# A change to a kernel

A Trainium2 kernel in Tile. Each change is traced through the code before it is run; then its result is given, and at the end why.

## The inputs

From the reference program:

~~~python
D_MODEL = 1024
BATCH = 1
SEQ = 1024
DEPTH = 1
CHUNK = 64
RET_HEADS = 4
RET_DK = 128
RET_DV = 256
RET_QK_WIDTH = RET_HEADS * RET_DK
RET_V_WIDTH = RET_HEADS * RET_DV
LRU_WIDTH = 1024
LRU_BLOCKS = 4
LRU_BLOCK = LRU_WIDTH // LRU_BLOCKS
LRU_CONV = 4
LRU_C = 8.0
LRU_MIN_RAD = 0.9
LRU_MAX_RAD = 0.999
D_FF = 3 * D_MODEL
FFN_CONV = 3
ROPE_BASE = 10000.0
RMS_EPS = 1e-6
GN_EPS = 1e-6
IN_SIZES = (RET_QK_WIDTH, RET_QK_WIDTH, RET_V_WIDTH, RET_V_WIDTH,
            LRU_WIDTH, LRU_WIDTH, D_MODEL, D_MODEL)
D_IN = sum(IN_SIZES)
SPLIT_POINTS = tuple(sum(IN_SIZES[:i + 1]) for i in range(len(IN_SIZES) - 1))
kernel_name = "chunk_causal_retention_rglru_gated_hybrid"
_drawn_inputs = setup_inputs
def setup_inputs(seed: int = 0) -> dict:
    key = jax.random.key(seed)
    ks = jax.random.split(key, 24)
    def nrm(k, shape, scale):
        return jax.random.normal(k, shape, jnp.float32) * scale
    def gain(k, shape):
        return 1.0 + 0.02 * jax.random.normal(k, shape, jnp.float32)
    x = jax.random.normal(ks[0], (BATCH, SEQ, D_MODEL), jnp.float32)
    start = jax.random.randint(ks[1], (BATCH, 1), 0, 64) * CHUNK
    positions = (start + jnp.arange(SEQ)[None, :]).astype(jnp.int32)
    u = jax.random.uniform(ks[12], (DEPTH, LRU_WIDTH), jnp.float32,
                           LRU_MIN_RAD ** 2, LRU_MAX_RAD ** 2)
    a0 = jnp.sqrt(u)
    lru_lambda = jnp.log(a0) - jnp.log1p(-a0)
    return {
        "x": x,
        "positions": positions,
        "norm1_w": gain(ks[2], (DEPTH, D_MODEL)),
        "w_in": nrm(ks[3], (DEPTH, D_MODEL, D_IN), D_MODEL ** -0.5),
        "merge_gate_b": nrm(ks[4], (DEPTH, 2, D_MODEL), 0.02),
        "ret_gn_w": gain(ks[5], (DEPTH, RET_V_WIDTH)),
        "w_ret_o": nrm(ks[6], (DEPTH, RET_V_WIDTH, D_MODEL), RET_V_WIDTH ** -0.5),
        "lru_conv_w": nrm(ks[7], (DEPTH, LRU_CONV, LRU_WIDTH), LRU_CONV ** -0.5),
        "lru_conv_b": nrm(ks[8], (DEPTH, LRU_WIDTH), 0.02),
        "lru_w_r": nrm(ks[9], (DEPTH, LRU_BLOCKS, LRU_BLOCK, LRU_BLOCK), LRU_BLOCK ** -0.5),
        "lru_b_r": nrm(ks[10], (DEPTH, LRU_BLOCKS, LRU_BLOCK), 0.02),
        "lru_w_i": nrm(ks[11], (DEPTH, LRU_BLOCKS, LRU_BLOCK, LRU_BLOCK), LRU_BLOCK ** -0.5),
        "lru_b_i": nrm(ks[13], (DEPTH, LRU_BLOCKS, LRU_BLOCK), 0.02),
        "lru_lambda": lru_lambda,
        "w_lru_o": nrm(ks[14], (DEPTH, LRU_WIDTH, D_MODEL), LRU_WIDTH ** -0.5),
        "w_out": nrm(ks[15], (DEPTH, D_MODEL, D_MODEL), D_MODEL ** -0.5),
        "norm2_w": gain(ks[16], (DEPTH, D_MODEL)),
        "ffn_w_up": nrm(ks[17], (DEPTH, D_MODEL, 2 * D_FF), D_MODEL ** -0.5),
        "ffn_conv_w": nrm(ks[18], (DEPTH, FFN_CONV, D_FF), FFN_CONV ** -0.5),
        "ffn_conv_b": nrm(ks[19], (DEPTH, D_FF), 0.02),
        "ffn_w_down": nrm(ks[20], (DEPTH, D_FF, D_MODEL), D_FF ** -0.5),
        "norm_f_w": gain(ks[21], (D_MODEL,)),
    }
def setup_inputs(seed=0):
    import zlib
    import numpy as np
    out = dict(_drawn_inputs(seed))
    spreads = {}
    factors = {'norm1_w': 3.523,
     'merge_gate_b': 8.0,
     'ret_gn_w': 7.903,
     'lru_conv_b': 9.326,
     'lru_b_r': 52.314,
     'lru_b_i': 39.811,
     'norm2_w': 12.268,
     'ffn_conv_b': 17.492,
     'norm_f_w': 7.543}
    for name, (base, spread) in spreads.items():
        noise = np.random.default_rng([zlib.crc32(name.encode()), seed]).standard_normal(out[name].shape)
        drawn = base * np.exp(spread * noise) if base else spread * noise
        out[name] = __import__('jax').numpy.asarray(drawn.astype(out[name].dtype))
    for name, factor in factors.items():
        out[name] = (out[name] * factor).astype(out[name].dtype)
    return out
~~~

## The kernel

This version passes the check below. Parts that the changes do not touch are left out, as marked.

~~~python
import heapq
import math
import sys
from collections import deque
from contextlib import contextmanager
import numpy as np
import concourse.bass as bass
import concourse.tile as tile
from concourse import mybir
from concourse._compat import with_exitstack
F32 = mybir.dt.float32
F32R = mybir.dt.float32r
# ... lines 13 to 15 left out
P = 128
D = 1024
T = 1024
KT = 8
TH = 512
FF = 3072
HEADS = 4
EPS = 1e-6
_PARAMS = [
    ("norm1_w", 8), ("norm2_w", 8), ("merge_gate_b", 16), ("ret_gn_w", 8),
# ... lines 26 to 34 left out
C_INVF, C_KDEC, C_GEPS, C_MASK, C_ID = 0, 1, 5, 9, 9 + 512
NCONST = 9 + 512 + 128
def _consts():
    c = np.zeros((P, NCONST), np.float64)
    c[:, C_INVF] = np.tile((10000.0 ** (-(np.arange(64) / 64.0))).astype(np.float32), 2)
    i = np.arange(P)
    same = (i[:, None] // 64) == (i[None, :] // 64)
    cross = (i[:, None] < 64) & (i[None, :] >= 64)
    for h in range(HEADS):
# ... lines 44 to 49 left out
        c[:, C_KDEC + h] = dk * np.exp(lg * (127.0 - i))
        c[:, C_GEPS + h] = EPS * np.exp(-2.0 * lg * (i + 1.0))
    c[:, C_ID:C_ID + P] = np.eye(P)
    return c.astype(np.float32)
GAM128 = [math.exp(128 * math.log1p(-(2.0 ** (-5 - h)))) for h in range(HEADS)]
# ... lines 55 to 60 left out
def _turn_pieces(scale):
    from fractions import Fraction
    pi = Fraction(314159265358979323846264338327950288419716939937510, 10 ** 50)
    t = Fraction(scale) / (2 * pi)
# ... lines 65 to 67 left out
    for b in (12, 24, 36):
        v = Fraction(math.floor(lo * 2 ** b), 2 ** b)
        out.append(float(v))
        lo -= v
    return out
class VT:
    __slots__ = ("kind", "shape", "dt", "acc", "real", "slot", "left", "plan", "end", "name", "whole", "tracked", "w",
                 "alt")
    def __init__(self, kind, shape, dt, name):
        self.kind, self.shape, self.dt, self.name = kind, shape, dt, name
# ... lines 78 to 82 left out
        self.w = math.prod(shape[1:]) // TH if kind == "u" else 1
# ... lines 84 to 86 left out
        self.free = np.zeros(n)
# ... lines 88 to 118 left out
    def __init__(self, real, shape, tracked=True):
        self.real, self.shape, self.tracked = real, tuple(shape), tracked
# ... lines 121 to 123 left out
class Ref:
    __slots__ = ("base", "ops", "shape", "box", "dims")
    def __init__(self, base, ops=(), shape=None, box=None, dims=()):
        self.base, self.ops = base, ops
        self.shape = tuple(base.shape) if shape is None else shape
        self.box, self.dims = box, dims
    def __getitem__(self, idx):
        t = idx if isinstance(idx, tuple) else (idx,)
        t = t + (slice(None),) * (len(self.shape) - len(t))
        shape, box = [], self.box
        dims = self.dims
        if box is None:
            box, dims = tuple((0, n) for n in self.shape), tuple(range(len(self.shape)))
        box, keep = list(box), []
        for d, (n, i) in enumerate(zip(self.shape, t)):
            a, b = (i, i + 1) if not isinstance(i, slice) else i.indices(n)[:2]
            if isinstance(i, slice):
                shape.append(b - a)
            if box:
                o = box[dims[d]][0]
                box[dims[d]] = (o + a, o + b)
                if isinstance(i, slice):
                    keep.append(dims[d])
        return Ref(self.base, self.ops + (("get", idx),), tuple(shape), tuple(box), tuple(keep))
    def bitcast(self, dt):
        return Ref(self.base, self.ops + (("bitcast", dt),), self.shape, self.box, self.dims)
    def alias(self, dt):
        return Ref(self.base, self.ops + (("alias", dt),), self.shape, self.box, self.dims)
    @property
    def dt(self):
        casts = [o[1] for o in self.ops if o[0] in ("bitcast", "alias")]
# ... lines 155 to 160 stand in the diff
        a = self.base.alt if any(o[0] == "alias" for o in self.ops) else self.base.real
        for o in self.ops:
            if o[0] == "alias":
                continue
            if o[0] == "get":
                a = a[o[1]]
            elif o[0] == "bitcast":
# ... lines 168 to 173 stand in the diff
    @property
    def n(self):
        return math.prod(self.shape[1:])
    @property
    def psum(self):
        return self.base.kind in ("g", "a")
def _hit(whole, a, b):
    if whole or not a or not b:
        return True
    return all(x[0] < y[1] and y[0] < x[1] for x, y in zip(a, b))
def _covers(whole, a, b):
    if whole or not a:
        return True
    return bool(b) and all(x[0] <= y[0] and y[1] <= x[1] for x, y in zip(a, b))
class Op:
    __slots__ = ("eng", "how", "args", "kw", "occ", "lat", "pred", "succ", "allocs", "uses", "pos", "ls",
                 "start", "ready", "side", "i", "tab", "slack", "dma", "line", "floor", "hold", "bias")
TABLES = {AF.Gelu_apprx_tanh: "gelu", AF.Sigmoid: "sig", AF.Tanh: "exp", AF.Exp: "exp", AF.Sqrt: "sqrt",
          AF.Silu: "silu", AF.Sin: "silu"}
class Engine:
    def __init__(self, prog, name):
        self.prog, self.name = prog, name
    def __getattr__(self, how):
        def call(*args, **kw):
            return self.prog.add(self, how, args, kw, sys._getframe(1).f_lineno)
        return call
class Prog:
    CAP = {"u": 0, "sm": 0, "g": 0, "a": 0}
    def __init__(self):
        self.ops = []
# ... lines 204 to 206 left out
        self.after = []
        self.floor = -1e9
        self.hold = 0.0
    def add(self, eng, how, args, kw, line):
        o = Op()
        o.i, o.eng, o.how, o.args, o.kw = len(self.ops), eng.name, how, args, kw
# ... lines 213 to 215 left out
        outs, ins = [args[0]], [a for a in args[1:] if isinstance(a, Ref)]
        for k, v in kw.items():
            if isinstance(v, Ref):
                (outs if k == "accum_out" else ins).append(v)
# ... lines 220 to 222 left out
        both = [(r.base, r.box or (), w) for r, w in both if r.base.tracked]
        for b, box, w in both:
            if isinstance(b, VT) and b not in uses:
                uses.append(b)
            for q, qw, qbox in b.acc:
                if (w or qw) and _hit(b.whole, box, qbox):
                    if q.eng == "PE" and o.eng == "PE":
# ... lines 230 to 234 left out
        for b, box, w in both:
            if w:
                if b.whole and o.eng == "PE":
                    b.acc = [x for x in b.acc if x[0].eng != "PE"]
                else:
                    b.acc = [x for x in b.acc if x[0] is o or not _covers(b.whole, box, x[2])]
            b.acc.append((o, w, box))
        for q in self.after:
            pred[q.i] = max(pred.get(q.i, 0), q.lat)
        self.after = []
        o.pred, o.uses, o.succ = [(self.ops[i], l) for i, l in pred.items()], uses, []
        for q, l in o.pred:
            q.succ.append((o, l))
# ... lines 248 to 251 left out
        if o.eng == "PE":
            self.t += o.occ
        self.ops.append(o)
        return o
    def cost(self, o, how, n, outs, ins, args, kw):
        ps = any(r.psum for r in ins)
# ... lines 258 to 263 left out
        elif o.eng == "PE":
            if how == "transpose":
                o.occ, o.lat = 108, 330
            elif args[1].dt is F32R:
# ... lines 268 to 270 left out
        elif o.eng == "DVE":
            if how in ("tensor_scalar", "tensor_copy", "memset") and not ps and not any(r.psum for r in outs):
                c = n / 1.92
            elif how == "tensor_tensor_scan":
                c = 2 * n / 0.96
            elif how in ("bn_stats", "bn_aggr"):
# ... lines 277 to 284 left out
        elif o.eng == "ACT":
# ... lines 286 to 289 left out
            o.occ, o.lat = c + (52 if ps else 95) + extra, c + (195 if ps else 230) + extra
# ... lines 291 to 299 left out
    def prune(self):
        live = set()
        for o in reversed(self.ops):
            outs = [o.args[0]] + [v for k, v in o.kw.items() if k == "accum_out"]
            if o.eng == "PE" or any(isinstance(r.base, Fixed) for r in outs) or any(q.i in live for q, _ in o.succ):
                live.add(o.i)
        kept = [o for o in self.ops if o.i in live]
# ... lines 307 to 311 left out
        self.ops = kept
    def plan(self):
        ops = self.ops
        asap = [0.0] * len(ops)
        for o in ops:
            t = o.pos if o.eng == "PE" and not o.side else 0.0
# ... lines 318 to 320 left out
        left = [len(o.succ) for o in ops]
        le = [1e18] * len(ops)
        heap = []
        back = {"DVE": 1e18, "ACT": 1e18, "SP": 1e18, "POOL": 1e18}
        def push(o):
            latest = le[o.i]
            if o.eng == "PE" and not o.side:
                latest = o.pos
            else:
                if not o.succ:
                    latest = min(latest, max(asap[o.i], o.pos) + (o.slack or 6000.0))
                if any(isinstance(a, Ref) and a.psum for a in o.args[1:]):
                    latest = min(latest, max(asap[o.i], o.pos) + (o.slack or 1000.0))
                elif o.slack is not None:
                    latest = min(latest, max(asap[o.i], o.pos) + o.slack)
            heapq.heappush(heap, (-latest, -o.i))
        for o in ops:
            if not o.succ:
                push(o)
        while heap:
            latest, i = heapq.heappop(heap)
            latest, o = -latest, ops[-i]
# ... lines 343 to 376 left out
        seen, end = set(), 0.0
# ... lines 378 to 392 left out
    def forward(self, caps):
        ops = self.ops
# ... lines 395 to 401 left out
        low = min(o.ls for o in ops)
        base = min(0.0, low) - 1000.0
        nb = int((max(o.ls + o.lat for o in ops) - base) / STEP) + 50
        occ = np.zeros(nb, np.int32)
        def bin_(t):
            return min(nb - 1, max(0, int((t - base) / STEP)))
        vts = {}
        for o in ops:
# ... lines 410 to 417 left out
        free = {k: [(0.0, i) for i in range(n)] for k, n in caps.items() if k != "u"}
        places = Places(caps["u"], self.LONG)
        hold = {}
        nleft = [len(o.pred) for o in ops]
        ready = {"DVE": [], "ACT": [], "SP": [], "POOL": [], "PE": []}
        main = deque(o for o in ops if o.eng == "PE" and not o.side)
        soon = {e: [] for e in ready}
        events = []
        for o in ops:
            o.ready = o.hold
            if nleft[o.i] == 0 and not (o.eng == "PE" and not o.side):
# ... lines 429 to 462 left out
        def start(o, t):
            nonlocal dma_free, tab, slip, n
            o.start = t
            lat, oc = o.lat, o.occ
            if o.eng == "ACT" and o.tab and o.tab != tab:
                tab = o.tab
                lat += 1290
                oc += 1290
            if o.dma:
                dma_free = max(t + 700, dma_free) + o.dma / 262144 * self.TILE
                lat = max(dma_free + self.LAND - t, 2300.0)
                if o.eng == "SP" and len(lands) < self.FIRST:
                    lands.append(t + lat)
                    heapq.heappush(events, t + lat)
            clock[o.eng] = t + oc
            done = t + lat
            order.append(o)
# ... lines 480 to 501 left out
            for q, l in o.succ:
                q.ready = max(q.ready, t + l + lat - o.lat + (self.MARGIN if q.eng == "PE" and q.side else 0.0))
                nleft[q.i] -= 1
                if nleft[q.i] == 0:
                    if not (q.eng == "PE" and not q.side):
# ... lines 507 to 509 left out
            if o.eng == "PE" and not o.side:
                slip = max(slip, t - o.pos)
        total = len(ops)
        stalls = []
        idle, t = 0, 0.0
        while n < total:
# ... lines 516 to 518 left out
            if not events:
                left = [o for o in ops if o.start is None]
# ... lines 521 to 526 left out
            for e in ("PE", "ACT", "DVE", "SP", "POOL"):
                if clock[e] > t:
                    continue
                while soon[e] and soon[e][0][0] <= t:
                    _, i = heapq.heappop(soon[e])
                    heapq.heappush(ready[e], (ops[i].ls, i))
                pick, key, seen, held = None, 1e18, 0, []
                while ready[e] and seen < self.LOOK:
                    k, i = heapq.heappop(ready[e])
                    held.append((k, i))
                    if k >= key:
                        break
                    o = ops[i]
# ... lines 540 to 546 left out
                mine = main[0] if e == "PE" and main else None
# ... lines 548 to 574 left out
    def emit(self, engines, make, behind):
        at, sent = {}, []
        for o in self.order:
            if o.line not in at:
                at[o.line] = eval(compile("\n" * (o.line - 1) + "lambda f, a, k: f(*a, **k)", __file__, "eval"))
            for v in o.allocs:
                v.real = make(v)
            for r in (*o.args, *o.kw.values()):
                if isinstance(r, Ref) and any(k[0] == "alias" for k in r.ops) and r.base.alt is None:
                    r.base.alt = make(r.base, F32R)
            real = engines[o.eng]
            args = [a.ap() if isinstance(a, Ref) else a for a in o.args]
            kw = {k: a.ap() if isinstance(a, Ref) else a for k, a in o.kw.items()}
            inst = at[o.line](getattr(real, o.how), args, kw)
            if o.dma and o.eng == "SP" and len(sent) < self.FIRST:
                if len(sent) >= self.AHEAD:
                    behind(inst, sent[-self.AHEAD])
                sent.append(inst)
SMALL = (("par", (P, NPAR)), ("cst", (P, NCONST)), ("st", (P, 16)), ("nst", (P, 7, 8)), ("lt", (P, 2, 8)),
         ("state0", (P, 256)), ("state1", (P, 256)), ("bst", (P, 4, 6)),
# ... lines 595 to 601 stand in the diff
STD_U = 0
STD_W = 0
STD_RO = 0
STD_LO = 0
UNS = 1
LEAD = 3
LEADU = 4
LEADI = 4
RATE = 3.5
SLACK = 45000.0
FLOOR1 = 26000
HOLD2 = 14000.0
WARM = 8
DUM = 6
UNI = 0
UNU = 1
TSLACK = 8000.0
TEARLY = 6000.0
RELOAD = 0
RNORM = 0
X1K = 1
HALVES = 0
LATE2 = 2
SQSLACK = 40000.0
PRE = (0, 0, 4, 2)
PRE_AT = 8
PRE_STEP = 2
DOWN_AT = (5, 7, 9, 11, 13, 15)
SEQ = "g y0 h0 x0 g y1 h1 x1 g y2 h2 x2 g y3 h3 x3 g g g g"
FLAT, PAIR, QUAD = (P, 2 * TH), (P, 2, TH), (P, 2, 2, TH)
class Job:
    def __init__(self, src, op, emit, done=None, post=None, fast=True, pre=None, js=(0, 1, 2, 3), shape=FLAT,
                 fine=False, early=False, pres=None, late=False):
        self.src, self.op, self.emit, self.done, self.post = src, op, emit, done, post
        self.fast, self.pre, self.js, self.shape, self.fine, self.early, self.pres = fast, pre, js, shape, fine, early, pres
        self.late = late
def record(prog, fx):
# ... lines 639 to 646 stand in the diff
    def get(name, shape=(P, TH), dt=F32):
        return Ref(VT("u", shape, dt, name))
    def sm():
        return Ref(VT("sm", (P, P), F32, "sc"))
    def bank(kind="g"):
        return Ref(VT(kind, (P, TH), F32, kind))
    def pc(name, i):
        return par[:, PCOL[name] + i:PCOL[name] + i + 1]
    def cut(t, h):
        if h is None:
            return t
        return t[:, h] if len(t.shape) == 3 else t[:, TH * h:TH * h + TH]
    def ph(d):
        return d.rearrange("p (h c) -> p h c", h=2)
    @contextmanager
    def within(slack, side=False):
        was = prog.slack, prog.side
        prog.slack, prog.side = slack, side
        yield
        prog.slack, prog.side = was
# ... lines 667 to 672 left out
    def blocks(jb):
        raw, blk, sums = {}, {}, []
        def load(m):
            if m not in raw:
                if jb.fine:
                    raw[m] = get("wf"), get("wf")
                    for h in range(2):
                        SY.dma_start(raw[m][h], cut(jb.src(m), h))
                else:
                    raw[m] = get("wr", FLAT)
                    SY.dma_start(raw[m], jb.src(m))
            return raw[m]
        def both(a, b, t, here=False):
            hi, lo = split(t, "w", here)
            blk[a], blk[b] = (hi, lo, 0), (hi, lo, TH)
        def block(nm):
# ... lines 689 to 697 left out
            elif jb.pres is not None:
                if nm == "A22":
                    t = get("wf")
                    SY.dma_start(t, cut(jb.src(1), 1))
                    blk[nm] = *split(t, "w", True), 0
                else:
                    i = int(nm[1])
                    t = get("wr", FLAT)
                    SY.dma_start(t, jb.pres[i // 2])
                    both(nm, f"S{i + 1}", t, True)
            elif nm == "S1":
                r1, r2 = load(0), load(1)
                s = get("ws", FLAT)
                V.tensor_add(cut(s, 0), cut(r2, 0), cut(r2, 1))
                V.tensor_add(cut(s, 1), cut(s, 0), cut(r1, 0))
                sums.append(s)
                both("S1", "S2", s)
            elif nm == "S3":
                r1, r2 = load(0), load(1)
                V.tensor_add(cut(r1, 0), cut(r1, 0), cut(r2, 0))
                V.tensor_add(cut(r1, 1), cut(r1, 1), cut(sums[0], 1))
                both("S3", "S4", r1, True)
            else:
                hi, lo = split(cut(load(1), 1), "w", True)
# ... lines 722 to 724 left out
    back, count, todo = deque(), [0], []
    def advance(budget):
        budget *= max(1, len(back))
        while back and budget > 0:
            prog.floor = 60000.0
            with within(SLACK, True):
                c = next(back[0], None)
            prog.floor = -1e9
# ... lines 733 to 739 left out
    def after(jb):
        g = jb.post() if jb.post is not None else None
        if g is not None:
            back.append(g)
        count[0] += 1
        if todo and count[0] >= PRE_AT and (count[0] - PRE_AT) % PRE_STEP == 0:
            back.append(presum(*todo.pop(0)))
    def mm_std(group):
        made = [(blocks(jb), [get("ua", jb.shape), get("ub", jb.shape)]) for jb in group]
        for h in range(2):
            for jb, (block, d) in zip(group, made):
                ps = [bank(), bank()]
                for k in range(KT):
                    o = jb.op[f"B{k // 4 + 1}{h + 1}", k % 4]
                    for m in range(2):
                        hi, lo, c0 = block(f"A{m + 1}{k // 4 + 1}")
                        c = slice(c0 + 128 * (k % 4), c0 + 128 * (k % 4) + 128)
                        for i, (a, b) in enumerate(PASSES):
                            PE.matmul(ps[m], (hi, lo)[a][:, c], o[b], start=k == 0 and i == 0,
                                      stop=k == 7 and i == 2)
                        if jb.fine and h == 0 and k == 0 and m == 0:
                            prog.side = None
                            for _ in range(DUM):
                                PE.matmul(warm[1][:, 0:P], warm[0], warm[0], start=True, stop=True)
                            prog.side = False
                    if k % 2 == 1:
                        advance(RATE)
                for m in range(2):
                    with within(3000.0):
                        jb.emit(m, h, ps[m], d[m], 1.0)
                        if h == 1 and jb.done is not None:
                            jb.done(m, d[m])
                if h == 1:
                    after(jb)
    def mm_fast(jb):
        block = blocks(jb)
        d = [get("ua", jb.shape), get("ub", jb.shape)]
        X, Y, Z = bank(), bank(), bank()
        def prod(ps, an, bn, first):
            hi, lo, c0 = block(an)
            n = 0
            for j in jb.js:
                c = slice(c0 + 128 * j, c0 + 128 * j + 128)
                o = jb.op[bn, j]
                for a, b in PASSES:
                    PE.matmul(ps, (hi, lo)[a][:, c], o[b], start=first and n == 0, stop=n == 11,
# ... lines 786 to 788 left out
        def keep(ps, m, h, scale=1.0):
            with within(1200.0):
                S.activation(cut(d[m], h), ps, AF.Copy, scale=scale)
        def total(ps, m, h):
            u = cut(d[m], h)
            with within(1200.0):
                (V.tensor_sub if m else V.tensor_add)(u, u, ps)
# ... lines 796 to 800 left out
        with within(1200.0):
            S.activation(Y, X, AF.Copy)
# ... lines 803 to 823 left out
        with within(3000.0):
            jb.emit(1, 1, cut(d[1], 1), d[1], 1.0)
# ... lines 826 to 831 left out
        with within(3000.0):
            jb.emit(0, 1, cut(d[0], 1), d[0], 1.0)
# ... lines 834 to 925 left out
    def operand(op, fetch, names, here=True):
# ... lines 927 to 931 left out
    def tsets(op, fetch, own=False):
        for jp in range(2):
            b11, b12, b21, b22 = (fetch(n, jp) for n in ("B11", "B12", "B21", "B22"))
            t1, t2 = get("ts", PAIR), get("ts", PAIR)
# ... lines 936 to 944 left out
    def rows_of(r, side, slack=1000.0):
        one = sm()
        V.memset(one, 1.0)
        for h in range(2):
            with within(slack, side):
                ps = bank()
# ... lines 951 to 957 left out
        S.activation(hi, t, AF.Copy, scale=w)
# ... lines 959 to 963 left out
    def start_transposed():
# ... lines 965 to 983 left out
        for h in range(0 if UNI else 2):
            for k in range(KT):
                t = q[k // 2][:, k % 2, h]
                SY.dma_start(t, xt[h, k])
                h1u[f"B{k // 4 + 1}{h + 1}", k % 4] = scaled_split(t, pc("norm1_w", k), "h")
        prog.floor = FLOOR1
        for t in range(8):
            b = get("xs", FLAT)
# ... lines 992 to 1002 left out
        prog.floor = -1e9
# ... lines 1004 to 1024 left out
    def rotary_tables():
        MAGIC = 12582912.0
        pi = get("pos", (P, TH), I32)
# ... lines 1028 to 1030 left out
        ang, m, a, f, r = (get("rot") for _ in range(5))
        V.tensor_copy(ang, pi)
        V.tensor_scalar(ang, ang, cst[:, C_INVF:C_INVF + 1], None, ALU.mult)
        def rnd(dst, src, scale=1.0):
            V.tensor_scalar(dst, src, scale, MAGIC, ALU.mult, ALU.add)
# ... lines 1036 to 1053 left out
        p3 = two_pi - p1 - p2
        def wrap(dst):
            rnd(m, dst, 1.0 / two_pi)
            for p in (p1, p2, p3):
# ... lines 1058 to 1074 left out
        for i in range(0, 4 if UNI else 2, 2):
            for t in (f, a):
                for hf in range(2 if UNI else 0):
                    src = slice(64 * hf, 64 * hf + 64)
                    V.tensor_mul(t[src, :], t[src, :], cut(row[0], hf)[src, :])
            V.tensor_scalar(m, a, -1.0, None, ALU.mult)
            for hf in range(2):
                src, to = slice(64 * hf, 64 * hf + 64), slice(TH * hf, TH * hf + TH)
                SY.dma_start(rot_d[i, 0:64, to], f[src, :])
                SY.dma_start(rot_d[i, 64:128, to], f[src, :])
                SY.dma_start(rot_d[i + 1, 0:64, to], m[src, :])
                SY.dma_start(rot_d[i + 1, 64:128, to], a[src, :])
    xl = {}
    def emit_as(func=None):
        def emit(m, h, src, d, sign):
            t = cut(d, h)
            if func is not None:
                S.activation(t, src, func, scale=sign)
            elif src.psum:
                S.activation(t, src, AF.Copy, scale=sign)
# ... lines 1095 to 1103 left out
    def lru_block(n, xl):
# ... lines 1105 to 1108 left out
        xc = get("xc", (P, 2, T))
        for m in range(2):
            ch = 2 * n + m
            c, src = xc[:, m], xl[m]
            S.activation(c, src, AF.Identity, bias=pc("lru_conv_b", ch), scale=pc("lru_conv_w", 24 + ch))
            for s in (1, 2, 3):
                yield 1.2
                w = pc("lru_conv_w", 8 * (3 - s) + ch)
                V.scalar_tensor_tensor(c[:, s:], src[:, :T - s], w, c[:, s:], ALU.mult, ALU.add)
        for h in range(2):
            at = slice(TH * h, TH * h + TH)
# ... lines 1120 to 1122 left out
            for m in range(2):
                for g, bn, t in ((0, "lru_b_r", rr), (1, "lru_b_i", ii)):
                    ps = bank("a")
                    q = 0
                    for k in range(2):
                        cs = slice(256 * k + 128 * m, 256 * k + 128 * m + 128)
                        for a, b in PASSES:
                            PE.matmul(ps, wg[a][:, g, cs], xs[b][:, k], start=q == 0, stop=q == 5)
                            q += 1
                    S.activation(t[:, m], ps, AF.Sigmoid, bias=pc(bn, 2 * n + m))
                    yield 0.8
            V.tensor_mul(ii, ii, xc[:, :, at])
            for m in range(2):
                S.activation(th[:, m], rr[:, m], AF.Tanh, scale=lhalf[:, 2 * n + m:2 * n + m + 1])
            yield 1.2
            for m in range(2):
                S.activation(rr[:, m], rr[:, m], AF.Exp, scale=lneg[:, 2 * n + m:2 * n + m + 1])
            V.scalar_tensor_tensor(rr, rr, 1.0, th, ALU.add, ALU.mult)
            S.activation(rr, rr, AF.Identity, scale=-1.0, bias=1.0)
# ... lines 1142 to 1144 left out
            SY.dma_start(y, y_d[2 * n:2 * n + 2, :, at].rearrange("m p c -> p m c"))
# ... lines 1146 to 1149 left out
            for m in range(2):
                k = st[:, m:m + 1]
                V.tensor_tensor_scan(th[:, m], rr[:, m], ii[:, m], 0.0 if h == 0 else k, ALU.mult, ALU.add)
                if h == 0:
                    V.tensor_copy(k, th[:, m, TH - 1:TH])
                yield 1.2
            V.tensor_mul(y, y, th)
            SY.dma_start(u_d[2 * n:2 * n + 2, :, at].rearrange("m p c -> p m c"), y)
            yield 1.2
        if n >= 2:
            yield from sums_of(from_dram(u_d), to_d[1], n - 2)
    qk, gg = {}, {}
    kd, vt, ob = {}, {}, {}
    def rotary_head(hd, qk):
        for m in range(2):
            if m == 0 or UNI:
                tab = [get("rt", FLAT) for _ in range(2)]
                for i in range(2):
                    SY.dma_start(tab[i], rot_d[2 * m + i])
            t = qk[m]
            w = get("qs", FLAT)
            SY.dma_start(w[0:64, :], t[64:128, :])
            SY.dma_start(w[64:128, :], t[0:64, :])
            V.tensor_mul(t, t, tab[0])
            V.tensor_mul(w, w, tab[1])
            yield 1.8
# ... lines 1176 to 1191 stand in the diff
            for g in range(2):
                t = get("vt", (P, 2, 256))
                b0 = 4 * h + 2 * g
                SY.dma_start(t, v_d[hd // 2, b0:b0 + 2, :, 256 * (hd % 2):256 * (hd % 2) + 256].rearrange("b p c -> p b c"))
                vt[h, g] = t
            for b in range(4):
                first = h == 0 and b == 0
                last = h == 1 and b == 3
# ... lines 1200 to 1205 stand in the diff
                p2 = bank("a")
                if not first:
# ... lines 1208 to 1220 stand in the diff
                        V.scalar_tensor_tensor(rst[1 - cur], rst[cur], GAM128[hd], p3[:, 0:256],
                                               ALU.mult, ALU.add)
                    cur = 1 - cur
                V.bn_stats(bst[:, b, :], o)
                V.bn_aggr(mv[:, b, :], bst[:, b, :])
                yield 1.5
            V.tensor_scalar(rs[:, 0, :], mv[:, :, 1], cst[:, C_GEPS + hd:C_GEPS + hd + 1], None, ALU.add)
            rstd_of(rs[:, 1, :], rs[:, 0, :], rs[:, 2, :])
# ... lines 1229 to 1251 stand in the diff
    def with_row(done, func=None, bias=None):
        def then(m, t):
            V.tensor_mul(t, t, row[0])
            if func is not None:
                S.activation(t, t, func, **({} if bias is None else {"bias": bias(m)}))
            done(m, t)
        return then
    def emit_gate(which, n, scaled):
        def emit(m, h, src, d, sign):
            t = cut(d, h)
            if scaled:
                S.copy(t, src)
                V.tensor_mul(t, t, cut(row[0], h))
                src = t
            S.activation(t, src, AF.Sigmoid, bias=pc("merge_gate_b", 8 * which + 2 * n + m), scale=sign)
        return emit
    def from_dram(src):
        def fetch(n, jp):
            t = get("bf", PAIR)
            k, h = 4 * (int(n[1]) - 1) + 2 * jp, int(n[2]) - 1
            SY.dma_start(t, src[k:k + 2, :, TH * h:TH * h + TH].rearrange("k p c -> p k c"))
            return t
        return fetch
    og, u = {}, {}
# ... lines 1276 to 1281 left out
    def ret_o_job(n):
        g = {}
        def emit(m, h, src, d, sign):
            if m not in g:
                g[m] = get("sgl", FLAT)
                SY.dma_start(g[m], sg_d[0, 2 * n + m])
            times(cut(g[m], h), src, sign)
        return Job(pair_src(w_ro, n), og, emit, lambda m, d: SY.dma_start(t1_d[2 * n + m], g[m]), fast=n >= STD_RO,
                   pres=pre_of.get(("r", n)))
    def lru_o_job(n):
        g = {}
        q = mixq[n] = get("mix", QUAD)
        def emit(m, h, src, d, sign):
            if m not in g:
                g[m] = get("sgl", PAIR)
                SY.dma_start(g[m], ph(sg_d[1, 2 * n + m]))
                SY.dma_start(q[:, m], ph(t1_d[2 * n + m]))
            times(cut(g[m], h), src, sign)
        return Job(pair_src(w_lo, n), u, emit, lambda m, d: V.tensor_add(q[:, m], q[:, m], g[m]), fast=n >= STD_LO,
                   shape=PAIR, pres=pre_of.get(("l", n)))
    def values_first():
# ... lines 1303 to 1316 left out
        for n, (h, c) in enumerate(((0, 0), (1, 0), (1, 1), (0, 1))):
            ps = [bank() for _ in range(4)]
            for k in range(KT):
# ... lines 1320 to 1322 left out
                for i, t in order:
                    i, j = PASSES[i]
                    PE.matmul(ps[t], a[i][:, 128 * t:128 * t + 128], b[j], start=k == 0 and i + j == 0,
                              stop=k == KT - 1 and i == 1)
                    if n == 0 and k == 0 and i == 1 and t == 3:
                        prog.side = None
                        for _ in range(DUM):
                            PE.matmul(warm[1][:, 0:P], warm[0], warm[0], start=True, stop=True)
                        prog.side = False
            for t in range(4):
                with within(3000.0):
                    o, at = get("v"), 4 * h + t
                    r = nst[:, 1, at:at + 1]
                    if n < 2:
                        S.copy(o, ps[t])
                        with within(None, True):
                            V.tensor_scalar(o, o, r, None, ALU.mult)
                    else:
                        S.activation(o, ps[t], AF.Copy, scale=r)
                    SY.dma_start(v_d[c, at], o)
    jobs = []
    def add(i, emit, done=None, post=None):
        fast = len(jobs) >= STD_L
        jobs.append(Job(pair_src(w_in, i), h1 if fast or UNI else h1u, emit, done, post, fast=fast, fine=not jobs and not fast,
                        early=not UNI and fast and LEADI > 0 and len(jobs) < STD_L + 2))
    gates = [(w, n) for w in range(2) for n in range(4)]
    for what in SEQ.split():
        if what == "g":
            w, n = gates.pop(0)
            to = store(lambda m, w=w, n=n: sg_d[w, 2 * n + m])
            if UNI:
                add(16 + 4 * w + n, emit_as(),
                    with_row(to, AF.Sigmoid, lambda m, w=w, n=n: pc("merge_gate_b", 8 * w + 2 * n + m)))
            else:
                add(16 + 4 * w + n, emit_gate(w, n, len(jobs) < STD_L), to)
        elif what[0] == "y":
            n = int(what[1])
            to = store(lambda m, n=n: y_d[2 * n + m])
            if UNI:
                add(2 * n + 1, emit_as(), with_row(to, AF.Gelu_apprx_tanh))
            else:
                add(2 * n + 1, emit_as(AF.Gelu_apprx_tanh), to)
        elif what[0] == "x":
            n = int(what[1])
            add(2 * n, emit_as(), with_row(into(xl)) if UNI else into(xl), lambda n=n: lru_block(n, dict(xl)))
        else:
            hd = int(what[1])
            base = 8 + 2 * hd
            add(base, emit_as(), into(qk), lambda hd=hd: more_of(rotary_head(hd, dict(qk)), retention_head(hd, dict(qk))))
            add(base + 1, emit_as(None if UNI else AF.Silu), with_row(into(gg), AF.Silu) if UNI else into(gg),
                lambda hd=hd: ret_out(hd, dict(gg)))
    S.dma_start(par[:, 0:8], fx["params"][:, 0:8])
    one, ps = warm = sm(), bank()
    V.memset(one, 1.0)
    prog.side = None
    for _ in range(WARM):
        PE.matmul(ps[:, 0:P], one, one, start=True, stop=True)
    prog.side = False
    V.memset(st, 1.0)
    S.activation(st[:, 0:1], st[:, 1:2], AF.Sqrt)
    prog.hold = 14000.0
    SY.dma_start(par[:, 8:NPAR], fx["params"][:, 8:NPAR])
    SY.dma_start(cst, fx["consts"])
    prog.hold = 0.0
    start_transposed()
    prog.hold = HOLD2
# ... lines 1389 to 1392 left out
    prog.hold = 0.0
# ... lines 1394 to 1396 left out
    operand(og, from_dram(og_d), ("B11", "B21", "B22", "B12")[:4 if STD_RO else 3])
    sums_from(og, to_d[0])
    run([ret_o_job(n) for n in range(4)])
    operand(u, from_dram(u_d), ("B11", "B21", "B22", "B12")[:4 if STD_LO else 3])
    sums_from(u, to_d[1])
# ... lines 1402 to 1404 left out
    def h2_steps():
        quad = of_quads(x1w)
        t1, t2 = {}, {}
        for kh in range(2):
            for jp in range(2):
# ... lines 1410 to 1412 left out
                if kh == 0:
                    t1[jp] = get("ts", PAIR)
                    V.tensor_sub(t1[jp], quad("B11", jp), quad("B12", jp))
                    put(h2, "T1", jp, split(t1[jp], "b"))
                else:
                    b12, b21, b22 = (quad(n, jp) for n in ("B12", "B21", "B22"))
                    t = t1[jp]
# ... lines 1420 to 1427 left out
    def out_job(n):
        q = x1q[n] = get("x1q", QUAD)
        seen = set()
        def emit(m, h, src, d, sign):
# ... lines 1432 to 1436 left out
            if n == 3 and HALVES:
                if len(x1w) < 4:
                    x1w.append(get("x1w", QUAD))
                S.activation(x1w[3][:, m, h], t, AF.Copy, scale=pc("norm2_w", 2 * n + m))
        def done(m, d):
# ... lines 1442 to 1446 left out
            if UNU:
                if m == 0:
                    x1w.append(get("x1w", QUAD) if n == 3 else q)
# ... lines 1450 to 1475 left out
    def turn(t, ch0, nch, part):
        ps = bank("a")
# ... lines 1478 to 1484 left out
    def turn2(t, ch0, part):
        ps = bank("a")
# ... lines 1487 to 1561 left out
        S.activation(c, src, AF.Identity, bias=pc("ffn_conv_b", i), scale=pc("ffn_conv_w", 48 + i))
# ... lines 1563 to 1597 left out
    def down_job(g, t):
        x1, fin = {}, set()
# ... lines 1600 to 1623 left out
        def done(m, d):
# ... lines 1625 to 1628 left out
            for c in (m, 1 - m):
                o, to = cut(d, c), out[rows(t, m), TH * c:TH * c + TH]
# ... lines 1631 to 1646 left out
def tile_trunk_layer(ctx, tc, x, positions, params, consts, normf, w_in, w_v, w_ro, w_lo,
# ... lines 1648 to 1650 left out
    pps = ctx.enter_context(tc.tile_pool(name="ps", bufs=1, space=bass.MemoryType.PSUM))
    pdr = ctx.enter_context(tc.tile_pool(name="dr", bufs=1, space=bass.MemoryType.DRAM))
    fx = {}
    for n, shape in SMALL:
        fx[n] = Ref(Fixed(pool.tile(list(shape), F32, tag=n, name=n), shape))
    fx["rst"] = [fx.pop("state0"), fx.pop("state1")]
    for n, shape in SPILL:
        fx[n + "_d"] = Ref(Fixed(pdr.tile(list(shape), F32, tag=n, name=n + "_d"), shape))
# ... lines 1659 to 1661 left out
        fx[n] = Ref(Fixed(a, a.shape, False))
    base = -(-nc._sbuf_addr_for_side("left") // 64) * 64
    nc.alloc_sbuf_tensor("arena", (P, CAPS["u"] * TH), F32, align_bytes=64)
    prog = Prog()
# ... lines 1666 to 1675 left out
        return p.tile(list(v.shape), v.dt, tag=f"{v.kind}{v.slot}", name=f"{name}_{count[name]}")
# ... lines 1677 to 1729 left out
~~~

## The check

Each version is built for the chip and then run in the instruction-level simulator with its race detector on. The run must end, and the outputs must be finite and agree with the reference within bounds. A version can fail by a data race, a semaphore race, a deadlock, NaN or inf, wrong values, a read of memory that it has not written, or a refusal by the build. The simulator fills memory that was never written with NaN and refuses most reads of bytes that still belong to an earlier tile. Tile gives a tile its slot at its first write; tiles of one tag take their slots in the order in which the code first writes them, while other ready work may be reordered; a deadlock over slots is found when the kernel is built.

## Change 1, to the kernel above

~~~diff
--- before.py
+++ after.py
@@ -155,6 +155,8 @@
         return casts[-1] if casts else self.base.dt
     def rearrange(self, pat, **kw):
         return Ref(self.base, self.ops + (("rearrange", pat, kw),), self.shape, self.box or ())
+    def view(self, f):
+        return Ref(self.base, self.ops + (("view", f),), self.shape, self.box or ())
     def to_broadcast(self, shape):
         return Ref(self.base, self.ops + (("bcast", shape),), tuple(shape), self.box or ())
     def ap(self):
@@ -168,6 +170,8 @@
                 a = a.bitcast(o[1])
             elif o[0] == "rearrange":
                 a = a.rearrange(o[1], **o[2])
+            elif o[0] == "view":
+                a = o[1](a)
             else:
                 a = a.to_broadcast(o[1])
         return a
@@ -595,7 +599,8 @@
          ("mv", (P, 4, 2)), ("rs", (P, 3, 4)), ("rowt", (P, T)))
 SPILL = (("og", (KT, P, T)), ("u", (KT, P, T)), ("y", (KT, P, T)), ("sg", (2, KT, P, T)), ("t1", (KT, P, T)),
          ("x1", (T, D)), ("td", (3, 4, 2, P, 2, TH)), ("to", (2, 4, 2, P, 2, TH)), ("ff", (3, 8, P, 2, 4, P)), ("rot", (4, P, T)),
-         ("ss", (12, 2, P, T)), ("v", (2, KT, P, TH)))
+         ("ss", (12, 2, P, T)), ("v", (2, KT, P, TH)),
+         ("kt", (HEADS, 2, 4, P, P)), ("ot", (HEADS, 2, 4, P, 2, P)))
 PASSES = ((0, 0), (0, 1), (1, 0))
 CAPS = {"u": 105, "sm": 4, "g": 6, "a": 2}
 STD_L = 0
@@ -639,8 +644,8 @@
     V, S, G, PE, SY = (Engine(prog, n) for n in ("DVE", "ACT", "POOL", "PE", "SP"))
     par, cst, st, nst, lt = (fx[n] for n in ("par", "cst", "st", "nst", "lt"))
     rst, bst, mv, rs = fx["rst"], fx["bst"], fx["mv"], fx["rs"]
-    og_d, u_d, y_d, sg_d, t1_d, x1_d, td_d, to_d, ff_d, rot_d, ss_d, v_d = (
-        fx[n + "_d"] for n in ("og", "u", "y", "sg", "t1", "x1", "td", "to", "ff", "rot", "ss", "v"))
+    og_d, u_d, y_d, sg_d, t1_d, x1_d, td_d, to_d, ff_d, rot_d, ss_d, v_d, kt_d, ot_d = (
+        fx[n + "_d"] for n in ("og", "u", "y", "sg", "t1", "x1", "td", "to", "ff", "rot", "ss", "v", "kt", "ot"))
     x, positions, normf, w_in, w_v, w_ro, w_lo, w_out, w_up, w_dn, w_gate, out, xt = (
         fx[n] for n in ("x", "positions", "normf", "w_in", "w_v", "w_ro", "w_lo", "w_out", "w_up", "w_dn", "w_gate", "out", "xt"))
     ident = cst[:, C_ID:C_ID + P]
@@ -1176,16 +1181,20 @@
             V.tensor_add(t, t, w)
             yield 1.8
         for h in range(2):
-            ps = bank("a")
-            for b in range(4):
-                bs = slice(128 * b, 128 * b + 128)
-                PE.transpose(ps[:, bs], cut(qk[1], h)[:, bs], ident)
-            t = get("kd")
-            S.activation(t, ps, AF.Copy, scale=cst[:, C_KDEC + hd:C_KDEC + hd + 1])
-            kd[h] = t
+            t = get("kx")
+            V.transpose(t.view(lambda a: a.rearrange("p (c b j) -> p c b j", c=4, b=4)),
+                        cut(qk[1], h).view(lambda a: a.rearrange("p (b c j) -> p c b j", b=4, c=4)))
+            SY.dma_start(kt_d[hd, h].rearrange("c p r -> p c r"), t.rearrange("p (c r) -> p c r", c=4))
+            yield 0.9
+            t, kd[h] = get("kl"), get("kd")
+            for c in range(4):
+                SY.dma_start(t[32 * c:32 * c + 32].rearrange("i (a r) -> i a r", a=4),
+                             kt_d[hd, h, c].rearrange("(a i) r -> i a r", a=4))
+            S.activation(kd[h].rearrange("p (b a j) -> p b a j", a=4, b=4), t.rearrange("p (a b j) -> p b a j", a=4, b=4),
+                         AF.Copy, scale=cst[:, C_KDEC + hd:C_KDEC + hd + 1])
             yield 0.5
     def retention_head(hd, qk):
-        cur = 0
+        cur, made = 0, []
         mask = cst[:, C_MASK + 128 * hd:C_MASK + 128 * hd + 128]
         for h in range(2):
             q, k = cut(qk[0], h), cut(qk[1], h)
@@ -1200,6 +1209,7 @@
                 bs = slice(128 * b, 128 * b + 128)
                 v = vt[h, b // 2][:, b % 2]
                 p1 = bank("a")
+                prog.after = made[-2:-1]
                 PE.matmul(p1[:, 0:128], k[:, bs], q[:, bs], start=True, stop=True)
                 s = sm()
                 scored = V.tensor_mul(s, p1[:, 0:128], mask)
@@ -1208,13 +1218,13 @@
                     prog.after = [scored]
                     PE.matmul(p2[:, 0:256], q[:, bs], rst[cur], start=True, stop=False)
                 PE.matmul(p2[:, 0:256], s, v, start=first, stop=True)
-                if b % 2 == 0:
-                    ob[h, b // 2] = get("ob")
-                o = ob[h, b // 2][:, 256 * (b % 2):256 * (b % 2) + 256]
+                if b == 0:
+                    ob[h] = get("ob", FLAT)
+                o = ob[h][:, 256 * b:256 * b + 256]
                 S.copy(o, p2[:, 0:256])
                 if not last:
                     p3 = bank("a")
-                    PE.matmul(p3[:, 0:256], kd[h][:, bs], v, start=True, stop=True)
+                    made.append(PE.matmul(p3[:, 0:256], kd[h][:, bs], v, start=True, stop=True))
                     if first:
                         V.tensor_copy(rst[1 - cur], p3[:, 0:256])
                     else:
@@ -1229,23 +1239,30 @@
             if RNORM:
                 V.scalar_tensor_tensor(rs[:, 2, :], mv[:, :, 0], -1.0, rs[:, 1, :], ALU.mult, ALU.mult)
             for b in range(4):
-                o = ob[h, b // 2][:, 256 * (b % 2):256 * (b % 2) + 256]
+                o = ob[h][:, 256 * b:256 * b + 256]
                 if RNORM:
                     S.activation(o, o, AF.Identity, scale=rs[:, 1, b:b + 1], bias=rs[:, 2, b:b + 1])
                     yield 0.3
                     continue
                 V.tensor_scalar(o, o, mv[:, b, 0:1], rs[:, 1, b:b + 1], ALU.subtract, ALU.mult)
                 yield 0.3
+            t = get("ox", FLAT)
+            V.transpose(t.view(lambda a: a.rearrange("p (c b j) -> p c b j", c=8, b=4)),
+                        ob[h].view(lambda a: a.rearrange("p (b c j) -> p c b j", b=4, c=8)))
+            SY.dma_start(ot_d[hd, :, :, :, h].rearrange("m c p r -> p (m c) r"), t.rearrange("p (c r) -> p c r", c=8))
+            yield 1.2
     def ret_out(hd, gg):
         for m in range(2):
-            for h in range(2):
-                ps = bank("a")
-                for b in range(4):
-                    c0 = 256 * (b % 2) + 128 * m
-                    PE.transpose(ps[:, 128 * b:128 * b + 128], ob[h, b // 2][:, c0:c0 + 128], ident)
-                g = cut(gg[m], h)
-                V.scalar_tensor_tensor(g, ps, pc("ret_gn_w", 2 * hd + m), g, ALU.mult, ALU.mult)
-                yield 0.8
+            o = get("oc", FLAT)
+            for c in range(4):
+                SY.dma_start(o[32 * c:32 * c + 32].rearrange("i (a r) -> i a r", a=4),
+                             ot_d[hd, m, c].rearrange("(a i) h r -> i a (h r)", a=4))
+            yield 0.5
+            for i in range(4):
+                g = gg[m].rearrange("p (b r) -> p b r", b=8)[:, :, 32 * i:32 * i + 32]
+                V.scalar_tensor_tensor(g, o[:, 256 * i:256 * i + 256].rearrange("p (b j) -> p b j", b=8),
+                                       pc("ret_gn_w", 2 * hd + m), g, ALU.mult, ALU.mult)
+                yield 0.35
             SY.dma_start(og_d[2 * hd + m], gg[m])
         if hd >= 2:
             yield from sums_of(from_dram(og_d), to_d[0], hd - 2)
~~~

### Trace

1. Hunks in order.
   - `Ref.view` and its branch in `ap()`: a rearrangement given as a lambda; shape and box are kept.
   - `SPILL` gains `kt` (4,2,4,128,128) and `ot` (4,2,4,128,2,128) in DRAM; `record` unpacks `kt_d` and `ot_d`.
   - `rotary_head`: PE transposes and their "a" bank go. New are tag `kx`, a DVE transpose, a store to `kt_d`, four loads into `kl`, and an ACT copy into `kd[h]`.
   - `retention_head`: `made` and `prog.after = made[-2:-1]`; `ob[h]` becomes one FLAT tile. After normalization come a DVE transpose to `ox` and a store to `ot_d`.
   - `ret_out`: PE transposes and their bank go; new are four loads per m into `oc` and four `scalar_tensor_tensor` per m.

2. `Ref.view`. It records `("view", f)` and `ap()` runs `a = o[1](a)` on the real access pattern. The box is `self.box or ()`. For a fresh tile that is `()`, and both `_hit` and `_covers` treat an empty box as the whole tile, so the dependency is wide, never narrow. For `cut(qk[1], h)` the real box is kept. The lambdas capture no loop variable. Nothing is lost here.

3. The names. `fx[n + "_d"]` is filled for every `SPILL` entry, so `kt_d` and `ot_d` exist. The unpack lists have 14 targets and 14 names in the same order. The `Fixed` objects are tracked by default, so a load after a store gets an edge in `add`.

4. First half of the key path. The old result was kd[r, 128b+d] = k[d, 128b+r] times the decay of row r.
   - The Trainium skill's VectorE page says the DVE transpose works on 32×32 blocks only, not 128×128, and goes to SBUF; source and destination are both SBUF here.
   - The input view `"p (b c j) -> p c b j"` reads token 128b+32c+j. The output view `"p (c b j) -> p c b j"` is plain.
   - With partition 32q+i, block (c,b): t[32q+i, 128c+32b+j] = k[32q+j, 128b+32c+i].
   - The store puts t[p, 128c+r] at kt_d[hd,h,c,p,r]: 128 partitions, c of 4, r of 128 on both sides.

5. Load back. For c, `t[32c:32c+32]` viewed `"i (a r) -> i a r"` takes `kt_d[hd,h,c]` viewed `"(a i) r -> i a r"`. So kl[32c+i, 128a+r] = kt_d[c, 32a+i, r], and with r = 32b+j this is k[32a+j, 128b+32c+i]. Partition p = 32c+i is the token inside block b, as needed. The column is ordered (a, b, j): head-dimension block outermost, token block inside. The four loads cover partitions 0 to 127, so the tile is fully written before ACT reads it.

6. The ACT copy must turn (a, b, j) into (b, a, j). Does it?
   - Output: `kd[h].rearrange("p (b a j) -> p b a j", a=4, b=4)`. Its dimensions in walking order have strides 128, 32, 1.
   - Input: `t.rearrange("p (a b j) -> p b a j", a=4, b=4)`. Its dimensions in walking order also have strides 128, 32, 1.
   - Both right sides repeat the order of their left sides, and names do not link the two operands; an instruction pairs elements by position. The copy is the flat identity kd[p, 128x+32y+j] = kl[p, 128x+32y+j].
   - First trip, x=0,y=0: right. x=0,y=1, column 32: kd holds k[0, 128+p], while block 0 needs k[32, p]. Middle, x=1,y=2, column 192: holds k[32, 256+p], needs k[64, 128+p]. Last, x=3,y=3: right.
   - Only the 4 diagonal 32-column groups of 16 are right. Shapes agree, so nothing refuses it.

7. Does a later line undo this? `made.append(PE.matmul(p3[:, 0:256], kd[h][:, bs], v, start=True, stop=True))` uses columns 128b..128b+127 as block b, with output partitions as head dimension. Block 0 therefore multiplies keys of tokens 0–127, 128–255, 256–383 and 384–511, all restricted to dimensions 0–31, against the values of tokens 0–127. The state `rst` is wrong from its first write, and `PE.matmul(p2[:, 0:256], q[:, bs], rst[cur], ...)` carries it into every block but the first. The queries still use the natural dimension order, so no relabelling cancels it. The values are finite.

8. Is the error large enough? For head 0, gamma is 1−1/32; later heads decay more slowly, so the state carries much of the retention output. Group normalization follows, then `ret_gn_w` scaled by 7.903. The damage is of the size of the signal in seven of eight blocks.

9. `prog.after = made[-2:-1]`. It is empty until two p3 matmuls exist, and then names the second-last. `add` returns the Op and `call` returns it. Each edge points to an earlier op, so no cycle arises from it. The list is cleared inside `add` by the p1 matmul.

10. `ob[h]`: blocks b=0..3 use columns 256b..256b+255 of a 1024-wide tile; all four are written by `S.copy` before the normalization and the transpose. `if b == 0` creates it once per h.

11. Output path. The input view `"p (b c j) -> p c b j"` with c=8 gives ox[32q+i, 128c+32b+j] = ob[32q+j, 256b+32c+i].
    - The store groups (m c) = 8 blocks, into slice h of `ot_d`.
    - The load gives oc[32c+i, 256a+128h+32b+j] = channel 128m+32c+i at token 512h+128b+32a+j.
    - For i: `g` takes tokens 128·b8+32i+j, and the `oc` slice 256i viewed (b j) has b8 = 4h+b. These match for i=0, 1 and 3. This path is right.
    - `g` indexes three axes of a Ref whose recorded shape has two. `zip` stops at two, the box is `()`, and `ap()` applies the index to the rearranged real pattern, so tracking is by whole tile.

12. Neighbours. The removed PE transposes took their bank waits with them; the new DMA, DVE and ACT work hangs on tile and DRAM accesses that `add` records and Tile orders with semaphores. The slot placement lines are left out, so arena pressure from `kx`, `kl`, `ox`, `oc` cannot be totalled. The Trainium skill does not say whether the 4-byte DVE transpose takes multi-dimensional views; that is the remaining build risk.

13. Weighing. The identity copy in step 6 is certain on every schedule and corrupts the retention state. A refusal of the DVE transpose would come earlier but no printed line supports it. The forecast is a run that ends with finite values that disagree with the reference.

Verdict before the run: it gives wrong values (chance of passing: 4 in 100).

### Result

The version passed the check.

## Why change 1 passed

A near version was refused by the build:

~~~text
AssertionError: matmul: the stationary operand (lhsT) lowers to [[512, 128], [128, 4], [1, 32]], which must be a [K, M] pattern with exactly one free dimension (got 3 dims including the partition dim); slice or rearrange lhsT so its free dims merge (the compiler back end: "RHS AP can only have one free dimension")
  line 1743, in kernel: tile_trunk_layer(tc, **args, out=y)
  line 1698, in tile_trunk_layer: prog.emit({"DVE": nc.vector, "ACT": nc.scalar, "POOL": nc.gpsimd, "PE": nc.tensor, "SP": nc.sync}, make, behind)
  line 592, in emit: inst = at[o.line](getattr(real, o.how), args, kw)
[cut]
~~~

From that version to this one:

~~~diff
--- before.py
+++ after.py
@@ -1187,9 +1187,10 @@
             SY.dma_start(kt_d[hd, h].rearrange("c p r -> p c r"), t.rearrange("p (c r) -> p c r", c=4))
             yield 0.9
-            kd[h] = get("kd")
+            t, kd[h] = get("kl"), get("kd")
             for c in range(4):
-                SY.dma_start(kd[h][32 * c:32 * c + 32].rearrange("i (a r) -> i a r", a=4),
+                SY.dma_start(t[32 * c:32 * c + 32].rearrange("i (a r) -> i a r", a=4),
                              kt_d[hd, h, c].rearrange("(a i) r -> i a r", a=4))
-            S.activation(kd[h], kd[h], AF.Copy, scale=cst[:, C_KDEC + hd:C_KDEC + hd + 1])
+            S.activation(kd[h].rearrange("p (b a j) -> p b a j", a=4, b=4), t.rearrange("p (a b j) -> p b a j", a=4, b=4),
+                         AF.Copy, scale=cst[:, C_KDEC + hd:C_KDEC + hd + 1])
             yield 0.5
     def retention_head(hd, qk):
@@ -1224,6 +1225,5 @@
                 if not last:
                     p3 = bank("a")
-                    made.append(PE.matmul(p3[:, 0:256], kd[h].view(lambda a, b=b: a.rearrange("p (a b j) -> p b a j", a=4, b=4)[:, b]),
-                              v, start=True, stop=True))
+                    made.append(PE.matmul(p3[:, 0:256], kd[h][:, bs], v, start=True, stop=True))
                     if first:
                         V.tensor_copy(rst[1 - cur], p3[:, 0:256])
@@ -1259,8 +1259,9 @@
                              ot_d[hd, m, c].rearrange("(a i) h r -> i a (h r)", a=4))
             yield 0.5
-            g = gg[m].view(lambda a: a.rearrange("p (b a j) -> p b a j", b=8, a=4))
-            V.scalar_tensor_tensor(g, o.view(lambda a: a.rearrange("p (a b j) -> p b a j", a=4, b=8)),
-                                   pc("ret_gn_w", 2 * hd + m), g, ALU.mult, ALU.mult)
-            yield 1.2
+            for i in range(4):
+                g = gg[m].rearrange("p (b r) -> p b r", b=8)[:, :, 32 * i:32 * i + 32]
+                V.scalar_tensor_tensor(g, o[:, 256 * i:256 * i + 256].rearrange("p (b j) -> p b j", b=8),
+                                       pc("ret_gn_w", 2 * hd + m), g, ALU.mult, ALU.mult)
+                yield 0.35
             SY.dma_start(og_d[2 * hd + m], gg[m])
         if hd >= 2:
~~~

The place most easily broken is the key operand of the state matmul. The loads leave `kl` with column 128a+32b+j holding k[32a+j, 128b+p], so the 128 columns of token block b are four runs of 32 at a stride of 128.

The near version handed PE that view: the `kd[h].view(...)[:, b]` operand lowered to `[[512, 128], [128, 4], [1, 32]]`, and the build refused it. The rule, one free dimension for the stationary operand, comes from the message.

Here the copy takes `t.rearrange("p (a b j) -> p b a j", a=4, b=4)` into `kd[h].rearrange("p (b a j) -> p b a j", a=4, b=4)`. In walking order (b, a, j) the input strides are 32, 128, 1 and the output strides 128, 32, 1. So kd[p, 128b+32a+j] = k[32a+j, 128b+p], and `kd[h][:, bs]` is one contiguous run of 128. The separate `kl` tile also keeps the permutation from overwriting columns it has not yet read.

The output path holds too: `oc` slice 256i, viewed (b j), meets tokens 128b+32i+j for all four i. Whether the near version's three-free-dimension `scalar_tensor_tensor` would have been accepted is not run. The pass is a simulator result.

On a chip. No chip run of this version is shown, and a pass in the simulator leaves that open.

The trace in hindsight. Step 6 went wrong. The input is `t.rearrange("p (a b j) -> p b a j", a=4, b=4)`, but the step says that both right sides repeat the order of their left sides, which is false of the input. It then assigned strides 128, 32, 1 to both operands and called the copy a flat identity.

Reading the right side character by character gives input strides 32, 128, 1. Its own first trip shows the difference: at output column 32 (b=0, a=1) the source is `kl` column 128, which is k[32, p], the value the step said was needed.

Steps 7, 8 and 13 rest on that misreading: the state is not corrupted, and the claim of 4 right groups out of 16 falls.

Step 11 lists a match for i=0, 1 and 3; i=2 matches as well. Steps 4, 5, 9 and 10 recount correctly. The build risk left open in step 12, a DVE transpose of 4-byte data through multi-dimensional views, did not stop this run. The stationary operand's shape, the thing this version had to get right, was never tested as a legality question.

To carry over. When a copy permutes a layout through two rearranged views, copy both pattern strings exactly and write each operand's strides in walking order before judging it. When a matmul reads the result, check that its stationary slice merges into one free dimension.
